# A change to a kernel

A Trainium2 kernel in raw Bass. Each change is traced through the code before it is run; then its result is given, and at the end why.

## The inputs

From the reference program:

~~~python
D_MODEL = 1024
BATCH = 1
SEQ = 256
DEPTH = 2
N_A_LAYERS = DEPTH // 2
N_B_LAYERS = DEPTH - N_A_LAYERS
A_HEADS = 4
A_QK_DIM = D_MODEL // 2 // A_HEADS
A_V_DIM = D_MODEL // A_HEADS
A_CHUNK = 64
GATE_SOFTCAP = 15.0
A_IN_DIM = 2 * A_HEADS * A_QK_DIM + 2 * A_HEADS * A_V_DIM + 2 * A_HEADS
B_GROUPS = ((128, 1), (512, 4), (2048, 16))
N_GROUPS = len(B_GROUPS)
B_HEAD_DIM = 64
B_HEADS = D_MODEL // B_HEAD_DIM
B_BLOCK = 128
REL_BUCKETS = 32
REL_MAX_DIST = 2048
D_FF = 2816
CONV_WIDTH = 3
EPS = 1e-6
kernel_name = "yoco_mlstm_dilated_attn_convffn"
_drawn_inputs = setup_inputs
def setup_inputs(seed: int = 0) -> dict:
    key = jax.random.key(seed)
    ks = jax.random.split(key, 20)
    f32 = jnp.float32
    nrm = lambda k, s, sc: jax.random.normal(k, s, f32) * sc
    att_w = N_GROUPS * B_HEADS * B_HEAD_DIM
    return {
        "x": nrm(ks[0], (BATCH, SEQ, D_MODEL), 1.0),
        "a_norm_g": 1.0 + nrm(ks[1], (N_A_LAYERS, D_MODEL), 0.02),
        "a_w_in": nrm(ks[2], (N_A_LAYERS, D_MODEL, A_IN_DIM), D_MODEL ** -0.5),
        "a_b_if": jnp.concatenate([nrm(ks[3], (N_A_LAYERS, A_HEADS), 0.1),
                                   3.0 + 3.0 * jax.random.uniform(ks[4], (N_A_LAYERS, A_HEADS), f32)], axis=-1),
        "a_hnorm_g": 1.0 + nrm(ks[5], (N_A_LAYERS, A_HEADS, A_V_DIM), 0.02),
        "a_w_out": nrm(ks[6], (N_A_LAYERS, A_HEADS * A_V_DIM, D_MODEL), (A_HEADS * A_V_DIM) ** -0.5),
        "kv_norm_g": 1.0 + nrm(ks[7], (D_MODEL,), 0.02),
        "w_kv": nrm(ks[8], (D_MODEL, 2 * att_w), D_MODEL ** -0.5),
        "b_norm_g": 1.0 + nrm(ks[9], (N_B_LAYERS, D_MODEL), 0.02),
        "b_w_q": nrm(ks[10], (N_B_LAYERS, D_MODEL, att_w), D_MODEL ** -0.5),
        "b_w_out": nrm(ks[11], (N_B_LAYERS, B_HEADS * B_HEAD_DIM, D_MODEL), (B_HEADS * B_HEAD_DIM) ** -0.5),
        "rel_bias": nrm(ks[12], (REL_BUCKETS, N_GROUPS * B_HEADS), 0.5),
        "f_norm_g": 1.0 + nrm(ks[13], (DEPTH, D_MODEL), 0.02),
        "f_w_up": nrm(ks[14], (DEPTH, D_MODEL, 2 * D_FF), D_MODEL ** -0.5),
        "f_conv_w": nrm(ks[15], (DEPTH, CONV_WIDTH, 2 * D_FF), CONV_WIDTH ** -0.5),
        "f_conv_b": nrm(ks[16], (DEPTH, 2 * D_FF), 0.01),
        "f_w_down": nrm(ks[17], (DEPTH, D_FF, D_MODEL), D_FF ** -0.5),
        "final_norm_g": 1.0 + nrm(ks[18], (D_MODEL,), 0.02),
    }
def setup_inputs(seed=0):
    import zlib
    import numpy as np
    out = dict(_drawn_inputs(seed))
    spreads = {}
    factors = {'a_hnorm_g': 4.619,
     'kv_norm_g': 8.0,
     'b_norm_g': 8.0,
     'f_norm_g': 2.861,
     'f_conv_b': 5.929,
     'final_norm_g': 2.901}
    for name, (base, spread) in spreads.items():
        noise = np.random.default_rng([zlib.crc32(name.encode()), seed]).standard_normal(out[name].shape)
        drawn = base * np.exp(spread * noise) if base else spread * noise
        out[name] = __import__('jax').numpy.asarray(drawn.astype(out[name].dtype))
    for name, factor in factors.items():
        out[name] = (out[name] * factor).astype(out[name].dtype)
    return out
~~~

## The kernel

This version passes the check below. Parts that the changes do not touch are left out, as marked.

~~~python
from contextlib import ExitStack
import concourse.bass as bass
import numpy as np
from concourse import mybir
P = 128
D = 1024
S = 256
KD = D // P
NT = S // P
CW = 256
SLOT = KD * CW
RING = 3
AH, DK, DV = 4, 128, 256
FF = 2816
KF = FF // P
PAIRS = FF // CW
NG, BH, DH = 3, 16, 64
HB = CW // DH
NHB = BH // HB
EPS = 1e-6
CAP = 15.0
BUCKETS, MAXD = 32, 2048
GROUPS = ((128, 1), (512, 4), (2048, 16))
DIST = 384
MASKED = -1e30
DOWN_K = ((0, 8), (8, 16), (16, 22))
U_IN, U_AOUT = 0, 12
U_UP0, U_DOWN0 = 16, 38
U_QKV, U_BOUT = 50, 86
U_UP1, U_DOWN1 = 90, 112
U_END = 124
T_IN, T_AOUT = U_IN, U_AOUT
T_UP0, T_DOWN0 = 16, 38
T_QKV, T_BOUT = 42, 78
T_UP1, T_DOWN1 = 82, 104
E_UP0, E_QKV, E_UP1, E_END = 24, 68, 140, 184
WARM = 18
PIECE = 2
SHARE = 7
OB0, OB1 = ((4, 5), (0, 1), (2, 3), (4, 5)), ((0, 1), (2, 3), (4, 5), (0, 1))
HEAD_K = 6
Y_POOL = 5
FB = (2, 3, 0, 1)
PV_BANK = (5, 4)
V_A, V_KV, V_B, V_F0, V_F1, V_FIN, V_HN = range(0, 56, 8)
V_CONV = 56
V_END = V_CONV + 2 * 4 * 2 * KF
BODY = (("q", 1), ("k", 1), ("q", 2), ("k", 2), ("v", 0), ("v", 1), ("v", 2), ("q", 0), ("k", 0))
U_BODY = 52
F32 = mybir.dt.float32
F32R = mybir.dt.float32r
ALU = mybir.AluOpType
ACT = mybir.ActivationFunctionType
def distance_tables():
    dist = 255 - np.arange(DIST)
    exact = BUCKETS // 2
    d = np.maximum(dist, 0)
    ratio = np.log(np.maximum(d, 1) / exact) / np.log(MAXD / exact)
    large = np.minimum(exact + (ratio * (BUCKETS - exact)).astype(np.int64), BUCKETS - 1)
    bucket = np.where(d < exact, d, large)
    onehot = (bucket[None, :] == np.arange(BUCKETS)[:, None]).astype(np.float32)
    mask = np.stack([np.where((dist >= 0) & (dist % dil == 0) & (dist <= win), 0.0, MASKED)
                     for win, dil in GROUPS]).astype(np.float32)
    group = np.repeat(np.eye(NG, dtype=np.float32), BH, axis=1)
    return onehot, mask, group
def build(nc, xT, vectors, b_if, a_w_in, a_w_out, w_kv, b_w_q, b_w_out, rel_bias, f_w_up,
          f_w_down, onehot, mask, group, out):
    ctx = ExitStack()
    with ctx:
        sems = {}
        def sem(name):
            sems[name] = ctx.enter_context(nc.semaphore(name))
            return sems[name]
        at = [(int(nc.sbuf_base) + 63) // 64 * 64]
        def place(name, shape, dt=F32, arena=None):
            cur = at if arena is None else arena
            n = 4
            for s in shape[1:]:
                n *= s
            t = nc.alloc_sbuf_tensor_at(name, shape, dt, offset=cur[0])
            cur[0] += (n + 63) // 64 * 64
            return t
        raw = [place(f"raw{s}", [P, SLOT]) for s in range(RING)]
        whi = [place(f"whi{s}", [P, KD, CW], F32R) for s in range(RING)]
        wlo = [place(f"wlo{s}", [P, KD, CW], F32R) for s in range(RING)]
        X = place("X", [P, KD, S])
        xsA = place("xsA", [P, KD, 2, S], F32R)
        xsB = place("xsB", [P, KD, 2, S], F32R)
        ident = place("ident", [P, P])
        ones = place("ones", [P, P])
        vcols = place("vcols", [P, V_END])
        acc = place("acc", [P, S])
        sqf = place("sqf", [P, S])
        rstd = place("rstd", [P, S + NT])
        bif = place("bif", [AH, 2])
        epsc = place("epsc", [P, 1])
        onec = place("onec", [P, 1])
        wroot = place("wroot", [P, 1])
        base = at[0]
        ar = [base]
        hm = place("hm", [P, AH, 2, S], F32, ar)
        hsq = place("hsq", [P, AH, 2, S], F32, ar)
        wg = place("wg", [P, KD, 2 * AH], F32, ar)
        wg4 = place("wg4", [P, KD, 4, 32], F32R, ar)
        gtmp = place("gtmp", [64, S], F32, ar)
        qk_at = ar[0]
        qT = place("qT", [P, AH, S], F32, ar)
        kT = place("kT", [P, AH, S], F32, ar)
        Vm = place("Vm", [P, NT, AH * DV], F32, ar)
        sig = place("sig", [P, KD, S], F32, ar)
        gz = place("gz", [AH, 2, S], F32, ar)
        gt = place("gt", [AH, 2, S], F32, ar)
        gp = place("gp", [AH, S], F32, ar)
        gl = place("gl", [AH, S], F32, ar)
        gn = place("gn", [AH, S], F32, ar)
        gc = place("gc", [AH, S], F32, ar)
        gm = place("gm", [AH, S], F32, ar)
        gd = place("gd", [AH, S], F32, ar)
        gx = place("gx", [AH, S], F32, ar)
        gones = place("gones", [AH, S], F32, ar)
        sel = place("sel", [64, AH, P], F32, ar)
        selr = place("selr", [64, AH, P], F32R, ar)
        gmx = place("gmx", [64, 2, S], F32R, ar)
        bv = place("bv", [NG * BH, DIST], F32, ar)
        oh = place("oh", [BUCKETS, DIST], F32, ar)
        mk = place("mk", [NG, DIST], F32, ar)
        gs = place("gs", [NG, NG * BH], F32, ar)
        rb = place("rb", [BUCKETS, NG * BH], F32, ar)
        cS = place("cS", [P, NT, AH], F32, ar)
        EE = place("EE", [P, AH, 384], F32, ar)
        SD = place("SD", [P, AH, 384], F32, ar)
        EB = place("EB", [P, AH, S], F32, ar)
# ... lines 133 to 140 left out
        QT = place("QT", [P, NG, 2, S], F32, ar)
        KT = place("KT", [P, NG, 2, S], F32, ar)
        Vh = place("Vh", [P, NT, NG, CW], F32R, ar)
        Vl = place("Vl", [P, NT, NG, CW], F32R, ar)
        PTh = place("PTh", [P, HB, NG, 3, P], F32R, ar)
        PTl = place("PTl", [P, HB, NG, 3, P], F32R, ar)
        Bi = place("Bi", [P, 2, NG, S], F32, ar)
        SB = place("SB", [P, 2, NG * S], F32, ar)
# ... lines 149 to 156 left out
        Y = place("Y", [P, KD, S], F32, ar)
        assert at[0] <= nc.sbuf_usable_end
        bank = [ctx.enter_context(nc.psum_tensor(f"bank{b}", [P, 512], F32)) for b in range(3)]
        s_ps = ctx.enter_context(nc.psum_tensor("banks345", [P, 1536], F32))
        t_ps = ctx.enter_context(nc.psum_tensor("banks67", [P, 1024], F32))
# ... lines 162 to 165 left out
        def sq(q):
            return sqf[:, :] if q == 8 * 5 - 1 else bank[6 + q % 2][:, 0:S]
        bvd = nc.dram_tensor("bias_by_distance", (NG * BH, DIST), F32, kind="Internal")
        raw_in = [sem(f"raw_in{s}") for s in range(RING)]
        hi_done = [sem(f"hi_done{s}") for s in range(RING)]
        lo_done = [sem(f"lo_done{s}") for s in range(RING)]
        w_used = [sem(f"w_used{s}") for s in range(RING)]
        x_in = [sem("x_in0"), sem("x_in1")]
        first_in, first_hi = [[sem(f"{n}{u}") for u in range(2)] for n in ("first_in", "first_hi")]
# ... lines 175 to 215 left out
        block = ctx.enter_context(nc.Block())
        def rnd(n, i=0, step=0):
            return n // RING + i * (step // RING) if step else n // RING
        def ge(eng, s, v):
            if not (isinstance(v, int) and v <= 0):
                eng.wait_ge(s, v)
        def col(c):
            return vcols[:, c:c + 1]
        def head_out(hb, h, part):
            rows = slice((h % 2) * DH, (h % 2 + 1) * DH)
            dst = aTs[rows, bass.ds(hb * 2 + h // 2, 1), part, :]\
                .rearrange("p a (b t) -> p (a b) t", b=NT)
            src = bank[PV_BANK[h // 2]][rows, (h % 2) * S:(h % 2 + 1) * S]\
                .rearrange("p (b t) -> p b t", b=NT)[:, :, ::-1]
            return dst, src
        def n_v(n):
            last, j = divmod(n - U_BODY, 27)
            return last * 18 + 2 * (j - 4)
        def head_of(s):
            return 2 * (s // 4) + s % 2, s // 2 % 2
        def score_out(s):
            w = NG * P * (1 + s // 2 % 2)
            c = s % 2 * (768 if s // 2 % 2 else 512)
            return s_ps[:, c:c + w]
        def in_bank(t):
            return 5 if t == 3 else t % 3
        def qkv_bank(u, c, prologue):
            return 5 if prologue and 2 * u + c == 3 else (2 * u + c) % 3
        def conv_col(layer, tap, ch):
            return vcols[:, bass.ds(ch + (V_CONV + (4 * layer + tap) * 2 * KF), 1)]
        @block.sync
        def _(sp):
            def load(n, i, step, src, nk):
                s = n % RING
                if n >= RING:
                    sp.wait_ge(lo_done[s], rnd(n, i, step))
                sp.dma_start(raw[s][:, 0:nk * CW].rearrange("p (k c) -> p k c", c=CW),
                             src).then_inc(raw_in[s], 16)
            def cols(w, c):
                return w.rearrange("(k p) n -> p k n", p=P)[:, :, bass.ds(c, CW)]
# ... lines 256 to 262 left out
            for half in range(2):
                ks = slice(4 * half, 4 * half + 4)
                sp.dma_start(raw[1][:, half * SLOT // 2:(half + 1) * SLOT // 2]
                             .rearrange("p (k c) -> p k c", c=CW), cols(w_in, CW)[:, ks, :])\
                    .then_inc(raw_in[1] if half else first_in[1], 16)
            for u in range(2, 12):
                if u == 4:
                    sp.wait_ge(share_lo, 1)
                load(U_IN + u, 0, 0, cols(w_in, u * CW), KD)
            for u in range(4):
                load(U_AOUT + u, 0, 0, cols(a_w_out[0], u * CW), KD)
            def ffn(layer, u_up, u_down):
                w = f_w_up[layer]
                def pair(n, i, step, p):
                    load(n, i, step, cols(w, p * CW), KD)
                    load(n + 1, i, step, cols(w, p * CW + FF), KD)
# ... lines 279 to 284 left out
                with sp.Fori(0, 4) as i:
                    for j, (k0, k1) in enumerate(DOWN_K):
                        load(u_down + j, i, 3, wd[:, k0:k1, bass.ds(i * CW, CW)], k1 - k0)
            ffn(0, U_UP0, U_DOWN0)
            def block_unit(n, i, step, hb, kind, g):
                w = b_w_q[0] if kind == "q" else w_kv
                load(n, i, step, cols(w, hb * CW + (g + NG * (kind == "v")) * D), KD)
# ... lines 292 to 300 left out
            ffn(1, U_UP1, U_DOWN1)
            for done, n, k0, k1 in ((yn_done, 2, 0, 2), (yn_done, Y_POOL, 2, Y_POOL),
                                    (yp_done, 2, Y_POOL, Y_POOL + 2),
                                    (yp_done, KD - Y_POOL, Y_POOL + 2, KD)):
                sp.wait_ge(done, n)
                sp.dma_start(out[:, k0:k1, :], Y[:, k0:k1, :]).then_inc(y_out, 16)
            sp.wait_ge(y_out, 16 * 4)
            sp.wait_ge(bv_out, 16)
        @block.gpsimd
        def _(pool):
            g = nc.gpsimd
            g.memset(epsc[:], EPS).then_inc(consts, 1)
            g.memset(ones[:], 1.0).then_inc(consts, 1)
            g.memset(wg4[:, :, :, :].bitcast(F32), 0.0).then_inc(consts, 1)
            g.memset(ident[:], 0.0).then_inc(consts, 1)
            g.memset(gmx[:, :, :].bitcast(F32), 0.0).then_inc(consts, 1)
            g.memset(sel[:], 0.0).then_inc(consts, 1)
            g.memset(onec[:], 1.0).then_inc(consts, 1)
            g.memset(gones[:], 1.0).then_inc(consts, 1)
            pool.wait_ge(consts, 8)
            g.affine_select(out=ident[:], in_=ident[:], compare_op=ALU.not_equal, fill=1.0, base=0,
                            pattern=[[-1, P]], channel_multiplier=1).then_inc(consts, 1)
            for base_ in (0, -32):
                g.affine_select(out=sel[:], in_=sel[:], compare_op=ALU.not_equal, fill=1.0,
                                base=base_, pattern=[[-1, AH], [0, P]], channel_multiplier=1)\
                    .then_inc(consts, 1)
                pool.wait_ge(consts, 10 if base_ == 0 else 11)
            g.tensor_copy(selr[:, :, :], sel[:, :, :]).then_inc(consts, 1)
            def lo(n, i=0, step=0, k0=0):
                s = n % RING
                pool.wait_ge(hi_done[s], rnd(n, i, step) + 1)
                for ka in range(k0 - k0 % PIECE, KD, PIECE):
                    kb, ka = ka + PIECE, max(ka, k0)
                    o = g.tensor_tensor(wlo[s][:, ka:kb, :], raw[s][:, ka * CW:kb * CW]
                                        .rearrange("p (k c) -> p k c", c=CW),
                                        whi[s][:, ka:kb, :].bitcast(F32), ALU.subtract)
                o.then_inc(lo_done[s], 1)
            for n in range(U_IN, 6):
                if n % RING:
                    lo(n, k0=SHARE if n == 1 else 0)
            pool.wait_ge(dm_exp, 2 * AH)
            g.affine_select(out=EE[:, :, 0:S], in_=EE[:, :, 0:S], compare_op=ALU.is_ge, fill=0.0,
                            base=0, pattern=[[0, AH], [1, S]], channel_multiplier=-1)\
                .then_inc(dm_done, 1)
            g.affine_select(out=EE[:, :, S:384], in_=EE[:, :, S:384], compare_op=ALU.is_ge,
                            fill=0.0, base=0, pattern=[[0, AH], [1, P]], channel_multiplier=-1)\
                .then_inc(dm_done, 1)
            with pool.Fori(0, (U_END - 7) // RING) as i:
                for n in (7, 8):
                    lo(n, i, RING)
            pool.wait_ge(rstd_done, 5)
            for k in range(Y_POOL, KD):
                pool.wait_ge(yg_done, k - Y_POOL + 1)
                g.tensor_tensor(Y[:, k, :], Y[:, k, :], rstd[:, 0:S], ALU.mult)\
                    .then_inc(yp_done, 1)
        @block.scalar
        def _(act):
            a = nc.scalar
            def hi(n, i=0, step=0, k0=0, k1=KD):
                s = n % RING
                act.wait_ge(raw_in[s], (rnd(n, i, step) + 1) * 16)
                if n >= RING:
                    act.wait_ge(w_used[s], rnd(n, i, step))
                o = a.activation(whi[s][:, k0:k1, :], raw[s][:, k0 * CW:k1 * CW]
                                 .rearrange("p (k c) -> p k c", c=CW), ACT.Copy)
                if k1 == KD:
                    o.then_inc(hi_done[s], 1)
            def gained(k, sets):
                for dst, gain in sets:
                    a.activation(dst[:, bass.ds(k, 1), 0, :], X[:, bass.ds(k, 1), :], ACT.Copy,
                                 scale=vcols[:, bass.ds(k + gain, 1)]).then_inc(xhi_done, 1)
            def squared(k, q):
                a.activation(sq(q), X[:, bass.ds(k, 1), :].rearrange("p a t -> p (a t)"),
                             ACT.Square).then_inc(sq_done, 1)
            def post(k, q, sets, i=0, dq=0):
                act.wait_ge(x_new, q + i * dq + (1 - KD))
                act.wait_ge(acc_done, q + i * dq - 1)
                gained(k, sets)
                squared(k, q)
            def warm_root():
                a.activation(wroot[:, :], epsc[:, :], ACT.Sqrt).then_inc(warm, 1)
            def root_of(s, width, b):
                act.wait_ge(ss_done, s + 1)
                if s:
                    act.wait_ge(rstd_done, s)
                a.activation(rstd[:, 0:width], bank[b][:, 0:width], ACT.Sqrt, bias=epsc[:, 0:1],
                             scale=1.0 / D).then_inc(root_done, 1)
            def gate(k):
                act.wait_ge(ev_done, 16 + k + 1)
                a.activation(sig[:, k, :], sig[:, k, :], ACT.Sigmoid).then_inc(sig_done, 1)
            def m_hi(k):
                act.wait_ge(hg_done, k + 1)
                a.activation(xsB[:, k, 0, :], hm[:, k // 2, k % 2, :], ACT.Copy)\
                    .then_inc(mhi_done, 1)
            act.dma_start(vcols[:, :], vectors).then_inc(v_in, 16)
            act.wait_ge(consts, 1)
            warm_root()
            act.wait_ge(v_in, 16)
            for half in range(2):
# ... lines 400 to 402 left out
                if half == 0:
                    act.wait_ge(first_in[0], 16)
                    a.activation(whi[0][:, 0:4, :], raw[0][:, 0:4 * CW]
                                 .rearrange("p (k c) -> p k c", c=CW), ACT.Copy)\
                        .then_inc(first_hi[0], 1)
            hi(0, k0=4)
            squared(0, 0)
            squared(1, 1)
            act.wait_ge(first_in[1], 16)
            a.activation(whi[1][:, 0:4, :], raw[1][:, 0:4 * CW]
                         .rearrange("p (k c) -> p k c", c=CW), ACT.Copy).then_inc(first_hi[1], 1)
            for k in (2, 3):
                act.wait_ge(acc_done, k - 1)
                squared(k, k)
            act.dma_start(wg[:, :, :], a_w_in[0].rearrange("(k p) n -> p k n", p=P)
                          [:, :, 12 * CW:12 * CW + 2 * AH]).then_inc(g_in, 16)
            hi(1, k0=4)
            for k in range(4, KD):
                act.wait_ge(acc_done, k - 1)
                squared(k, k)
            act.dma_start(bif[:, :], b_if).then_inc(g_in, 16)
            hi(2)
            root_of(0, S + NT, 7)
# ... lines 426 to 486 left out
            hi(14)
            def projected(u0, q0, sets):
                hi(u0 + 3)
                for u in range(4):
# ... lines 491 to 506 left out
                def first_tap(p, j):
                    g, c = divmod(j, 2)
                    act.wait_ge(ev_done, 4 * p + (e_up + j + 1))
                    ge(act, mul_done if g else silu_done, p + p0)
                    ch = p * 2 + (KF * g + c)
                    a.activation(cb[:, j, :], bank[FB[j]][:, 0:S], ACT.Identity,
                                 scale=conv_col(layer, 2, ch), bias=conv_col(layer, 3, ch))\
                        .then_inc(t1_done, 1)
                def h_hi(p):
                    act.wait_ge(mul_done, p + (p0 + 1))
                    a.activation(hs[:, bass.ds(p * 2, 2), 0, :], hb_, ACT.Copy)\
                        .then_inc(hhi_done, 1)
# ... lines 519 to 553 left out
            def block(i, step, last):
                n0 = U_BODY + (27 if last else 0)
                hb = NHB - 1 if last else i
                def load_bias(h):
                    src = bass.AP(bvd, (hb * HB + h) * DIST, [[1, P], [BH * DIST, NG], [1, S]])
                    act.dma_start(Bi[:, h % 2, :, :], src).then_inc(bi_in[h], 16)
                def soft(s):
                    h, tt = head_of(s)
                    w = NG * P * (1 + tt)
                    act.wait_ge(nmx_done, hb * 8 + (s + 1))
                    a.activation(SB[:, s % 2, 0:w], SB[:, s % 2, 0:w], ACT.Exp,
                                 bias=nmx[:, s:s + 1], accum_out=lsum[:, s:s + 1])\
                        .then_inc(exp_done, 1)
                def v_hi(j, c):
                    if c:
                        act.wait_ge(w_used[(n0 + j) % RING], rnd(n0 + j, i, step) + 1)
                    else:
                        act.wait_ge(tile_done, hb * 9 + (T_QKV + 2 + j + 1))
                    a.activation(Vh[:, c, BODY[j][1], :], bank[(2 * (2 + j) + c) % 3][:, 0:S],
                                 ACT.Copy, scale=rstd[:, S + c:S + c + 1]).then_inc(vhi_done, 1)
                def p_hi(s):
                    h, tt = head_of(s)
                    act.wait_ge(tr_done, hb * 8 + (s + 1))
                    a.activation(PTh[:, h, :, tt:2 * tt + 1, :],
                                 t_ps[:, 0:NG * (1 + tt) * P]
                                 .rearrange("p (g b q) -> p g b q", g=NG, b=1 + tt), ACT.Copy)\
                        .then_inc(pthi_done, 1)
                def a_hi(h):
                    act.wait_ge(pv_done, hb * 2 + (h // 2 + 1))
                    a.activation(*head_out(hb, h, 0), ACT.Copy).then_inc(ahi_done, 1)
# ... lines 584 to 586 left out
                for j in range(4):
                    hi(n0 + j + 3, i, step)
                soft(0)
                for m in range(7):
# ... lines 591 to 595 left out
                    p_hi(m)
                    if m:
                        h0 = (m + 1) % 2 * (KD // 2)
                        hi(n0 + 4 + (m - 1) // 2 + 3, i, step, h0, h0 + KD // 2)
                if not last:
                    hi(n0 + 7 + 3, i, step)
                p_hi(7)
                a_hi(0)
                a_hi(1)
                a_hi(2)
                a_hi(3)
                if not last:
                    hi(n0 + 8 + 3, i, step)
            hi(U_QKV + 3)
            root_of(2, S + NT, 7)
            hi(U_QKV + 4)
            act.wait_ge(rstd_done, 3)
            with act.Fori(0, NHB - 1) as i:
                block(i, 9, False)
            block(0, 0, True)
            projected(U_BOUT, 24, ((xsB, V_F1),))
            ffn(1, U_UP1, E_UP1, U_DOWN1, 32, (), 3)
            for k in range(Y_POOL, KD):
                a.activation(Y[:, k, :], X[:, k, :], ACT.Copy, scale=col(V_FIN + k))\
                    .then_inc(yg_done, 1)
            root_of(4, S, 6)
        @block.vector
        def _(dve):
            v = nc.vector
            def lo(n, i=0, step=0, k0=0, k1=KD):
                if n % RING or n >= U_END:
                    return
                dve.wait_ge(hi_done[0], rnd(n, i, step) + 1)
                o = v.tensor_tensor(wlo[0][:, k0:k1, :],
                                    raw[0][:, k0 * CW:k1 * CW].rearrange("p (k c) -> p k c", c=CW),
                                    whi[0][:, k0:k1, :].bitcast(F32), ALU.subtract)
                if k1 == KD:
                    o.then_inc(lo_done[0], 1)
            def acc_clear(q):
                if q:
                    dve.wait_ge(ss_done, q // 8)
                v.memset(acc[:, :], 0.0).then_inc(acc_zero, 1)
                dve.wait_ge(acc_zero, q // 8 + 1)
            def gained(k, x0, sets, i=0, dq=0):
                for m, (dst, gain) in enumerate(sets):
                    dve.wait_ge(xhi_done, x0 + m + 1 + i * (dq * len(sets)))
                    v.scalar_tensor_tensor(dst[:, bass.ds(k, 1), 1, :], X[:, bass.ds(k, 1), :],
                                           vcols[:, bass.ds(k + gain, 1)],
                                           dst[:, bass.ds(k, 1), 0, :].bitcast(F32),
                                           ALU.mult, ALU.subtract).then_inc(xlo_done, 1)
            def added(q, i=0, dq=0):
                dve.wait_ge(sq_done, q + i * dq + 1)
                ge(dve, acc_done, q + i * dq)
                v.tensor_tensor(acc[:, :], acc[:, :], sq(q), ALU.add)\
                    .then_inc(acc_done, 1)
            def post(k, q, x0, sets, i=0, dq=0):
                gained(k, x0, sets, i, dq)
                if q < 8 * 5 - 1:
                    added(q, i, dq)
            def gated(k):
                dve.wait_ge(sig_done, k + 1)
                dve.wait_ge(hn_done, k // 2 + 1)
                hk = hm[:, k // 2, k % 2, :]
                v.scalar_tensor_tensor(hk, hk, col(V_HN + k), sig[:, k, :], ALU.mult, ALU.mult)\
                    .then_inc(hg_done, 1)
            def m_lo(k):
                dve.wait_ge(mhi_done, k + 1)
                v.tensor_tensor(xsB[:, k, 1, :], hm[:, k // 2, k % 2, :],
                                xsB[:, k, 0, :].bitcast(F32), ALU.subtract).then_inc(mlo_done, 1)
            def rstd_of(s, width):
                dve.wait_ge(root_done, s + 1)
                v.reciprocal(rstd[:, 0:width], rstd[:, 0:width]).then_inc(rstd_done, 1)
                dve.wait_ge(rstd_done, s + 1)
            def complete(c, m, n, i=0, step=0):
                if c:
                    dve.wait_ge(w_used[n % RING], rnd(n, i, step) + 1)
                else:
                    dve.wait_ge(tile_done, m + 1)
            def residual(k, c, m, n, b, i=0, step=0):
                complete(c, m, n, i, step)
                xk = X[:, bass.ds(k, 1), :].rearrange("p a t -> p (a t)")
                v.tensor_tensor(xk, xk, bank[b][:, 0:S], ALU.add).then_inc(x_new, 1)
            acc_clear(0)
            dve.wait_ge(v_in, 16)
            for half in range(2):
# ... lines 681 to 683 left out
                if half == 0:
                    dve.wait_ge(first_hi[0], 1)
                    v.tensor_tensor(wlo[0][:, 0:4, :], raw[0][:, 0:4 * CW]
                                    .rearrange("p (k c) -> p k c", c=CW),
                                    whi[0][:, 0:4, :].bitcast(F32), ALU.subtract)\
                        .then_inc(first_lo, 1)
            lo(0, k0=4)
            for k0, k1, done in ((0, 4, first_hi[1]), (4, SHARE, hi_done[1])):
                added(k0 // 2)
                added(k0 // 2 + 1)
                dve.wait_ge(done, 1)
                o = v.tensor_tensor(wlo[1][:, k0:k1, :], raw[1][:, k0 * CW:k1 * CW]
                                    .rearrange("p (k c) -> p k c", c=CW),
                                    whi[1][:, k0:k1, :].bitcast(F32), ALU.subtract)
            o.then_inc(share_lo, 1)
            for k in range(4, KD):
                added(k)
            rstd_of(0, S + NT)
            dve.wait_ge(wgh_done, 1)
            v.tensor_tensor(wg4[:, :, 2:4, 0:AH], wg[:, :, :].rearrange("p k (j h) -> p k j h", j=2),
                            wg4[:, :, 0:2, 0:AH].bitcast(F32), ALU.subtract).then_inc(wgl_done, 1)
            def head_done(h):
                dve.wait_ge(den_abs, h + 1)
                v.tensor_tensor(den[:, h, :], den[:, h, :], EB[:, h, :], ALU.max)\
                    .then_inc(dmax_done, 1)
                dve.wait_ge(dmax_done, h + 1)
                v.reciprocal(den[:, h, :], den[:, h, :]).then_inc(dinv_done, 1)
                dve.wait_ge(dinv_done, h + 1)
                dve.wait_ge(num_done, h + 1)
                v.tensor_tensor(hm[:, h, :, :],
                                bank[3 + h][:, :].rearrange("p (c t) -> p c t", c=2),
                                den[:, h:h + 1, :].to_broadcast([P, 2, S]), ALU.mult)\
                    .then_inc(hm_done, 1)
            def head_normed(h):
                dve.wait_ge(hroot_done, h // 2 + 1)
                v.reciprocal(hrs[:, h, :], hroot[:, h, :]).then_inc(hrs_done, 1)
                dve.wait_ge(hrs_done, h + 1)
                v.tensor_tensor(hm[:, h, :, :], hm[:, h, :, :],
                                hrs[:, h:h + 1, :].to_broadcast([P, 2, S]), ALU.mult)\
                    .then_inc(hn_done, 1)
            for u in range(12):
# ... lines 725 to 736 left out
                if u == 3:
# ... lines 738 to 752 left out
                    dve.wait_ge(gseq, 5)
                    v.tensor_tensor(gd[:, :], gn[:, :], gm[:, :], ALU.subtract).then_inc(gseq, 1)
                    dve.wait_ge(gseq, 5)
                    v.tensor_copy(gmx[0:AH, 0, :], gm[:, :]).then_inc(gmx_hi, 1)
                    dve.wait_ge(gmx_hi, 1)
                    v.tensor_tensor(gmx[32:32 + AH, 0, :], gm[:, :], gmx[0:AH, 0, :].bitcast(F32),
                                    ALU.subtract).then_inc(gmx_lo, 1)
                    dve.wait_ge(gates_done, 1)
                    v.tensor_copy(gmx[0:AH, 1, :], gx[:, :]).then_inc(gmx_hi, 1)
                    dve.wait_ge(gmx_hi, 2)
                    v.tensor_tensor(gmx[32:32 + AH, 1, :], gx[:, :], gmx[0:AH, 1, :].bitcast(F32),
                                    ALU.subtract).then_inc(gmx_lo, 1)
                if u == 5:
                    dve.wait_ge(ct_done, 1)
                    v.tensor_copy(cS[:, :, :].rearrange("p s h -> p (s h)"),
                                  bank[4][:, 0:NT * AH]).then_inc(cs_done, 1)
                    dve.wait_ge(cs_done, 1)
                    for h in range(AH):
                        dve.wait_ge(mb_done, 2 * (h // 2) + 2)
                        m = bank[5 + h // 2][:, (h % 2) * S:(h % 2 + 1) * S]
                        v.tensor_scalar(EE[:, h, 0:S], m, cS[:, 0, h:h + 1], 0.0,
                                        ALU.subtract, ALU.max).then_inc(ee_done, 1)
                        v.tensor_scalar(EE[:, h, S:384], m[:, P:S], cS[:, 1, h:h + 1], 0.0,
                                        ALU.subtract, ALU.max).then_inc(ee_done, 1)
                if u == 6:
                    for h in range(AH):
# ... lines 779 to 788 left out
                for c in range(2):
                    if (u, c) in ((7, 0), (7, 1), (8, 0), (9, 0)):
                        head_done(((7, 0), (7, 1), (8, 0), (9, 0)).index((u, c)))
                    if (u, c) in ((8, 1), (9, 1), (10, 0), (10, 1)):
                        head_normed(((8, 1), (9, 1), (10, 0), (10, 1)).index((u, c)))
                    t = 2 * u + c
                    complete(c, T_IN + u, U_IN + u)
                    ps = bank[in_bank(t)][:, 0:S]
                    if u < 2:
                        o = v.tensor_tensor(qT[:, 2 * u + c, :], ps, rstd[:, 0:S], ALU.mult)
                    elif u < 4:
                        o = v.tensor_tensor(kT[:, 2 * (u - 2) + c, :], ps, rstd[:, 0:S], ALU.mult)
                    elif u < 8:
                        o = v.tensor_scalar(Vm[:, c, (u - 4) * CW:(u - 3) * CW], ps,
                                            rstd[:, S + c:S + c + 1], None, ALU.mult)
                    else:
                        o = v.tensor_tensor(sig[:, 2 * (u - 8) + c, :], ps, rstd[:, 0:S], ALU.mult)
                    o.then_inc(ev_done, 1)
            for k in (4, 6):
                gated(k)
                gated(k + 1)
                m_lo(k)
                m_lo(k + 1)
            def outproj(u0, t0, q0, x0, sets, banks):
                acc_clear(q0)
                for u in range(4):
                    for c in range(2):
                        residual(2 * u + c, c, t0 + u, u0 + u, banks[u][c])
                    if u == 1:
                        lo(u0 + 3)
                        lo(u0 + 4)
                    for c in range(2):
                        dve.wait_ge(x_new, q0 + 2 * u + c + 1 - KD)
                        post(2 * u + c, q0 + 2 * u + c, x0 + 2 * u + c, sets)
            outproj(U_AOUT, T_AOUT, 8, 8, ((xsA, V_F0),), OB0)
            def ffn(layer, u_up, t_up, u_down, t_down, q0, x0, sets, s):
                f0, p0 = 4 * PAIRS * layer, PAIRS * layer
                def scaled(p, j, n, i, step):
                    g, c = divmod(j, 2)
                    complete(c, p * 2 + (t_up + g), n + g, i, step)
                    u = bank[FB[j]][:, 0:S]
                    v.tensor_tensor(u, u, rstd[:, 0:S], ALU.mult).then_inc(ev_done, 1)
                def taps(p, j):
                    g, c = divmod(j, 2)
                    dve.wait_ge(t1_done, 4 * p + (f0 + j + 1))
                    v.scalar_tensor_tensor(cb[:, j, 1:S], bank[FB[j]][:, 0:S - 1],
                                           conv_col(layer, 1, p * 2 + (KF * g + c)),
                                           cb[:, j, 1:S], ALU.mult, ALU.add).then_inc(cA_done, 1)
                    dve.wait_ge(cA_done, 4 * p + (f0 + j + 1))
                    v.scalar_tensor_tensor(cb[:, j, 2:S], bank[FB[j]][:, 0:S - 2],
                                           conv_col(layer, 0, p * 2 + (KF * g + c)),
                                           cb[:, j, 2:S], ALU.mult, ALU.add).then_inc(cB_done, 1)
                def product(p):
                    dve.wait_ge(silu_done, p + (p0 + 1))
                    dve.wait_ge(cB_done, 4 * p + (f0 + 4))
                    v.tensor_tensor(hb_, gb, cb[:, 2:4, :], ALU.mult).then_inc(mul_done, 1)
                def h_lo(p):
                    dve.wait_ge(hhi_done, p + (p0 + 1))
                    v.tensor_tensor(hs[:, bass.ds(2 * p, 2), 1, :], hb_,
                                    hs[:, bass.ds(2 * p, 2), 0, :].bitcast(F32), ALU.subtract)\
                        .then_inc(hlo_done, 1)
                def pair(n, p, i, step, first):
                    lo(n + 2, i, step)
                    if first:
                        rstd_of(s, S)
# ... lines 854 to 858 left out
                    taps(p, 0)
                    lo(n + 3, i, step)
                    if not first:
                        h_lo(p - 1)
# ... lines 863 to 875 left out
                def column(i, n, ii, step, last):
                    lo(n + 2, ii, step)
                    lo(n + 3, ii, step)
                    m = 6 if last else 0
                    for c in range(2):
                        residual(i * 2 + c, c, i + t_down, n + 2, 4 + c, ii, step)
                    if not last:
                        lo(n + 4, ii, step)
                    for c in range(2):
                        dve.wait_ge(x_new, q0 + m + c + 1 - KD + ii * (0 if last else 2))
                        post(i * 2 + c, q0 + m + c, x0 + (m + c) * len(sets), sets, ii,
                             0 if last else 2)
                    if last:
                        lo(n + 4)
                with dve.Fori(0, 3) as i:
                    column(i, u_down, i, 3, False)
# ... lines 892 to 894 left out
            def block(i, step, last):
                n0 = U_BODY + (27 if last else 0)
                hb = NHB - 1 if last else i
                def evac(j, c):
                    if j < 7 or not last:
                        read_qkv(n0 + j, i, step, hb * 9 + (2 + j), 2 + j, c, *BODY[j])
                def biased(s):
                    h, tt = head_of(s)
# ... lines 903 to 918 left out
                def normed(s):
                    w = NG * P * (1 + head_of(s)[1])
                    dve.wait_ge(exp_done, hb * 8 + (s + 1))
                    v.reciprocal(linv[:, s:s + 1], lsum[:, s:s + 1]).then_inc(linv_done, 1)
                    dve.wait_ge(linv_done, hb * 8 + (s + 1))
                    v.tensor_scalar(SB[:, s % 2, 0:w], SB[:, s % 2, 0:w], linv[:, s:s + 1], None,
                                    ALU.mult).then_inc(p_done, 1)
                def p_lo(s):
                    h, tt = head_of(s)
                    dve.wait_ge(pthi_done, hb * 8 + (s + 1))
                    v.tensor_tensor(PTl[:, h, :, tt:2 * tt + 1, :],
                                    t_ps[:, 0:NG * (1 + tt) * P]
                                    .rearrange("p (g b q) -> p g b q", g=NG, b=1 + tt),
                                    PTh[:, h, :, tt:2 * tt + 1, :].bitcast(F32), ALU.subtract)\
                        .then_inc(ptlo_done, 1)
                def a_lo(h):
                    dve.wait_ge(ahi_done, hb * HB + (h + 1))
                    dst, src = head_out(hb, h, 1)
                    v.tensor_tensor(dst, src, head_out(hb, h, 0)[0].bitcast(F32), ALU.subtract)\
                        .then_inc(alo_done, 1)
                for j in range(4):
                    lo(n0 + j + 2, i, step)
                    evac(j, 0)
                    evac(j, 1)
                biased(0)
                for m in range(7):
                    normed(m)
                    biased(m + 1)
                    if m:
                        h0 = (m + 1) % 2 * (KD // 2)
                        lo(n0 + 4 + (m - 1) // 2 + 2, i, step, h0, h0 + KD // 2)
                    evac(4 + m // 2, m % 2)
                    p_lo(m)
                normed(7)
                evac(7, 1)
                p_lo(7)
                a_lo(0)
                a_lo(1)
                evac(8, 0)
                a_lo(2)
                a_lo(3)
                evac(8, 1)
            def read_qkv(n, i, step, m, u, c, kind, g):
                complete(c, m + T_QKV, n, i, step)
                ps = bank[qkv_bank(u, c, n < U_BODY)][:, 0:S]
                if kind == "q":
                    o = v.scalar_tensor_tensor(
                        QT[:, g, c, :].rearrange("p (a t) -> p a t", a=NT)[:, :, ::-1],
                        ps.rearrange("p (a t) -> p a t", a=NT), DH ** -0.5,
                        rstd[:, 0:S].rearrange("p (a t) -> p a t", a=NT), ALU.mult, ALU.mult)
                elif kind == "k":
                    o = v.tensor_tensor(KT[:, g, c, :], ps, rstd[:, 0:S], ALU.mult)
                else:
                    dve.wait_ge(vhi_done, (n_v(n) + c + 1) + (i * 6 if step else 0))
                    o = v.scalar_tensor_tensor(Vl[:, c, g, :], ps, rstd[:, S + c:S + c + 1],
                                               Vh[:, c, g, :].bitcast(F32), ALU.mult, ALU.subtract)
                o.then_inc(ev_done, 1)
            lo(U_QKV + 2)
            rstd_of(2, S + NT)
            for u in range(2):
                if u:
                    lo(U_QKV + u + 2)
                for c in range(2):
                    read_qkv(U_QKV + u, 0, 0, u, u, c, "qk"[u], 0)
            with dve.Fori(0, NHB - 1) as i:
                block(i, 9, False)
            block(0, 0, True)
# ... lines 986 to 988 left out
            for k in range(Y_POOL):
                v.scalar_tensor_tensor(Y[:, k, :], X[:, k, :], col(V_FIN + k), rstd[:, 0:S],
                                       ALU.mult, ALU.mult).then_inc(yn_done, 1)
        @block.tensor
        def _(pe):
            t_ = nc.tensor
            def three(ps, hi_w, lo_w, hi_x, lo_x, first, last):
                t_.matmul(ps, hi_w, hi_x, start=first, stop=False)
                t_.matmul(ps, hi_w, lo_x, start=False, stop=False)
                return t_.matmul(ps, lo_w, hi_x, start=False, stop=last)
            def unit(n, xs, banks, i=0, step=0, ks=(0, KD), ktot=KD, wait_bank=(), k_wait=None,
                     part=None, token_major=False):
                s = n % RING
                if n:
                    pe.wait_ge(lo_done[s], rnd(n, i, step) + 1)
                k0, k1 = ks
                order = [(k, c) for k in range(k0, k1) for c in range(2)] if k_wait else \
                    [(k, c) for c in range(2) for k in range(k0, k1)]
                if part:
                    order = [(k, c) for k, c in order if part[0] <= k < part[1]]
                for k, c in order:
                    if k_wait and c == 0:
                        k_wait(k)
                    if k == k0 and c < len(wait_bank) and wait_bank[c] is not None:
                        ge(pe, *wait_bank[c])
                    cs = slice(c * P, (c + 1) * P)
                    first, last = k == 0, k == ktot - 1
                    kk = k - k0
                    if token_major:
                        ps = bank[banks[c]][:, 0:CW]
                        t_.matmul(ps, xs[:, k, 0, cs], whi[s][:, kk, :], start=first, stop=False)
                        t_.matmul(ps, xs[:, k, 0, cs], wlo[s][:, kk, :], start=False, stop=False)
                        mm = t_.matmul(ps, xs[:, k, 1, cs], whi[s][:, kk, :], start=False,
                                       stop=last)
                    else:
                        mm = three(bank[banks[c]][:, 0:S], whi[s][:, kk, cs], wlo[s][:, kk, cs],
                                   xs[:, k, 0, :], xs[:, k, 1, :], first, last)
                    if (k, c) == order[-1] and k == k1 - 1:
                        mm.then_inc(w_used[s], 1)
                    elif last:
                        mm.then_inc(tile_done, 1)
            def sums(s, b, tokens):
                pe.wait_ge(acc_done, 8 * (s + 1))
                mm = t_.matmul(bank[b][:, 0:S], ones[:], acc[:, :], start=True, stop=True)
                if tokens:
                    for tt in range(NT):
                        mm = t_.matmul(bank[b][:, S + tt:S + tt + 1], acc[:, tt * P:(tt + 1) * P],
                                       ones[:, 0:1], start=True, stop=True)
                mm.then_inc(ss_done, 1)
            def first_wait(k):
                pe.wait_ge(xlo_done, k + 1)
                if k == 0:
                    pe.wait_ge(first_lo, 1)
                elif k == 4:
                    pe.wait_ge(lo_done[0], 1)
            pe.wait_ge(consts, 2)
            for _ in range(WARM):
                t_.matmul(bank[4][:, 0:P], ones[:], ones[:], start=True, stop=True)
            for u in range(12):
# ... lines 1048 to 1116 left out
                if u in (7, 9):
                    for h in (0, 1) if u == 7 else (2, 3):
# ... lines 1119 to 1122 left out
                        if h % 2:
                            mm.then_inc(hss_done, 1)
            def outproj(u0, e0, xs, k_wait, q0, banks, begun):
                if not begun:
                    unit(u0, xs, banks[0], k_wait=k_wait, part=(0, HEAD_K))
                pe.wait_ge(ev_done, e0)
                unit(u0 + 1, xs, banks[1], part=(0, HEAD_K))
                unit(u0, xs, banks[0], k_wait=k_wait, part=(HEAD_K, KD))
                unit(u0 + 1, xs, banks[1], part=(HEAD_K, KD))
                unit(u0 + 2, xs, banks[2])
                unit(u0 + 3, xs, banks[3], wait_bank=[(x_new, q0 - KD + c + 1) for c in range(2)])
            def ffn(u_up, f0, u_down, p0, xs, x0, q0, s):
                def pair(n, p, i, step, first):
                    for g in range(2):
                        if first:
                            waits = [(x_new, q0 - KD - 3 + 2 * g + c) for c in range(2)]
                        else:
                            waits = [(cB_done, 4 * p + (f0 - 4 + 2 * g + c + 1)) for c in range(2)]
                        unit(n + g, xs, FB[2 * g:2 * g + 2], i, step, wait_bank=waits,
                             k_wait=(lambda k: pe.wait_ge(xlo_done, x0 + k + 1))
                             if first and not g else None)
                        if first and not g:
                            sums(s, 6, False)
# ... lines 1146 to 1158 left out
            def tile_of(n, i, step, ev, u, c, kind, k_wait=None, midway=None):
                s = n % RING
                if c == 0:
                    pe.wait_ge(lo_done[s], rnd(n, i, step) + 1)
                if n != U_QKV + 1:
                    pe.wait_ge(ev_done, ev + (c - 2))
# ... lines 1165 to 1181 left out
            def block(i, step, last):
                n0 = U_BODY + (27 if last else 0)
                hb = NHB - 1 if last else i
                def tile(j, c, midway=None):
                    if j < 7 or not last:
                        tile_of(n0 + j, i, step, hb * 18 + (E_QKV + 2 * (2 + j)), 2 + j, c,
                                BODY[j][0], midway=midway)
                    elif midway:
                        midway()
# ... lines 1191 to 1209 left out
                def turned(s):
                    tt = head_of(s)[1]
                    pe.wait_ge(p_done, hb * 8 + (s + 1))
                    if s:
                        pe.wait_ge(ptlo_done, hb * 8 + s)
                    for b in range(NG * (1 + tt)):
                        mm = t_.transpose(t_ps[:, b * P:(b + 1) * P],
                                          SB[:, s % 2, b * P:(b + 1) * P], ident[:])
                    mm.then_inc(tr_done, 1)
                def mixed(c, midway=None):
# ... lines 1220 to 1233 left out
                    mm.then_inc(pv_done, 1)
                def projected(k0, k1, midway=None):
                    s = U_BOUT % RING
                    pe.wait_ge(lo_done[s], rnd(U_BOUT) + 1)
                    pe.wait_ge(alo_done, HB * (NHB - 1))
                    pe.wait_ge(ev_done, E_UP1)
                    for k in range(k0, k1):
                        if midway and k == k0 + 2:
                            midway()
                        for c in range(2):
                            cs = slice(c * P, (c + 1) * P)
                            three(bank[c][:, 0:S], whi[s][:, k, cs], wlo[s][:, k, cs],
                                  aTs[:, k, 0, :], aTs[:, k, 1, :], k == 0, False)
# ... lines 1247 to 1282 left out
    def cols(a):
        return np.asarray(a).reshape(-1, P).T
# ... lines 1285 to 1298 left out
def kernel(**inputs):
    import concourse.bacc as bacc
    from concourse.bass_utils import run_bass_kernel_spmd
    nc = bacc.Bacc("TRN2", target_bir_lowering=False, num_devices=1)
    arrays = laid_out(inputs)
    args = [nc.dram_tensor(f"in_{n}", a.shape, mybir.dt.from_np(a.dtype), kind="ExternalInput").ap()
            for n, a in arrays.items()]
    out = nc.dram_tensor("out", (P, KD, S), F32, kind="ExternalOutput").ap()
    build(nc, *args, out)
    r = run_bass_kernel_spmd(nc, [{f"in_{n}": a for n, a in arrays.items()}], core_ids=[0])
    return np.ascontiguousarray(r.results[0]["out"].transpose(2, 1, 0).reshape(1, S, D))
~~~

## The check

Each version is built for the chip and then run in the instruction-level simulator with its race detector on. The run must end, and the outputs must be finite and agree with the reference within bounds. A version can fail by a data race, a semaphore race, a deadlock, NaN or inf, wrong values, a read of memory that it has not written, or a refusal by the build. The simulator fills memory that was never written with NaN and refuses most reads of bytes that still belong to an earlier tile.

## Change 1, to the kernel above

~~~diff
--- before.py
+++ after.py
@@ -81,21 +81,21 @@
             cur[0] += (n + 63) // 64 * 64
             return t
         raw = [place(f"raw{s}", [P, SLOT]) for s in range(RING)]
+        vcols = place("vcols", [P, V_END])
+        ident = place("ident", [P, P])
+        bif = place("bif", [AH, 2])
+        epsc = place("epsc", [P, 1])
         whi = [place(f"whi{s}", [P, KD, CW], F32R) for s in range(RING)]
+        onec = place("onec", [P, 1])
+        wroot = place("wroot", [P, 1])
         wlo = [place(f"wlo{s}", [P, KD, CW], F32R) for s in range(RING)]
         X = place("X", [P, KD, S])
+        acc = place("acc", [P, S])
+        sqf = place("sqf", [P, S])
+        ones = place("ones", [P, P])
+        rstd = place("rstd", [P, S + NT])
         xsA = place("xsA", [P, KD, 2, S], F32R)
         xsB = place("xsB", [P, KD, 2, S], F32R)
-        ident = place("ident", [P, P])
-        ones = place("ones", [P, P])
-        vcols = place("vcols", [P, V_END])
-        acc = place("acc", [P, S])
-        sqf = place("sqf", [P, S])
-        rstd = place("rstd", [P, S + NT])
-        bif = place("bif", [AH, 2])
-        epsc = place("epsc", [P, 1])
-        onec = place("onec", [P, 1])
-        wroot = place("wroot", [P, 1])
         base = at[0]
         ar = [base]
         hm = place("hm", [P, AH, 2, S], F32, ar)
@@ -335,9 +335,9 @@
                                         .rearrange("p (k c) -> p k c", c=CW),
                                         whi[s][:, ka:kb, :].bitcast(F32), ALU.subtract)
                 o.then_inc(lo_done[s], 1)
-            for n in range(U_IN, 6):
-                if n % RING:
-                    lo(n, k0=SHARE if n == 1 else 0)
+            lo(1, k0=SHARE)
+            lo(2)
+            lo(5)
             pool.wait_ge(dm_exp, 2 * AH)
             g.affine_select(out=EE[:, :, 0:S], in_=EE[:, :, 0:S], compare_op=ALU.is_ge, fill=0.0,
                             base=0, pattern=[[0, AH], [1, S]], channel_multiplier=-1)\
@@ -346,8 +346,7 @@
                             fill=0.0, base=0, pattern=[[0, AH], [1, P]], channel_multiplier=-1)\
                 .then_inc(dm_done, 1)
             with pool.Fori(0, (U_END - 7) // RING) as i:
-                for n in (7, 8):
-                    lo(n, i, RING)
+                lo(8, i, RING)
             pool.wait_ge(rstd_done, 5)
             for k in range(Y_POOL, KD):
                 pool.wait_ge(yg_done, k - Y_POOL + 1)
@@ -623,14 +622,15 @@
         def _(dve):
             v = nc.vector
             def lo(n, i=0, step=0, k0=0, k1=KD):
-                if n % RING or n >= U_END:
+                s = n % RING
+                if s == 2 or n >= U_END:
                     return
-                dve.wait_ge(hi_done[0], rnd(n, i, step) + 1)
-                o = v.tensor_tensor(wlo[0][:, k0:k1, :],
-                                    raw[0][:, k0 * CW:k1 * CW].rearrange("p (k c) -> p k c", c=CW),
-                                    whi[0][:, k0:k1, :].bitcast(F32), ALU.subtract)
+                dve.wait_ge(hi_done[s], rnd(n, i, step) + 1)
+                o = v.tensor_tensor(wlo[s][:, k0:k1, :],
+                                    raw[s][:, k0 * CW:k1 * CW].rearrange("p (k c) -> p k c", c=CW),
+                                    whi[s][:, k0:k1, :].bitcast(F32), ALU.subtract)
                 if k1 == KD:
-                    o.then_inc(lo_done[0], 1)
+                    o.then_inc(lo_done[s], 1)
             def acc_clear(q):
                 if q:
                     dve.wait_ge(ss_done, q // 8)
@@ -952,6 +952,7 @@
                 normed(7)
                 evac(7, 1)
                 p_lo(7)
+                lo(n0 + 9, i, step)
                 a_lo(0)
                 a_lo(1)
                 evac(8, 0)
~~~

### Trace

1. Hunks in order.
 - Layout: the same constants, scratch tiles and big tiles are placed in a new order. Shapes and names are unchanged, and `base = at[0]` still follows them.
 - Pool start: `lo` for n = 1 (tail), 2, 5. The former n = 4 is dropped.
 - Pool loop: n = 8 + 3i only. The former 7 + 3i is dropped.
 - Vector `lo`: now acts for slots 0 and 1, on `raw[s]`, `whi[s]`, `wlo[s]`, `hi_done[s]`, `lo_done[s]`.
 - Vector `block`: one added `lo(n0 + 9, i, step)` after `p_lo(7)`.

2. Does the layout change overflow or overlap? `place` rounds every tile to 64 bytes and advances one cursor. The set of tiles is the same, so `base` has the same value and the arena behind it does not move. Every tile still owns its range. Closed by `cur[0] += (n + 63) // 64 * 64`.

3. Is the subtraction legal on the vector engine? The operands are SBUF tiles starting at partition 0, so both inputs share a quadrant. The slot 0 form was the same instruction. Legal.

4. Pool coverage. `(U_END - 7) // RING` = 117 // 3 = 39 trips: n = 8, 11, ..., 122. With 2 and 5, that is every slot 2 unit below 124. For n = 1, the vector engine writes rows 0 to 6 (`share_lo`), and Pool writes row 7 with `lo(1, k0=SHARE)` and increments `lo_done[1]` to 1. Slot 2 is complete.

5. The vector engine must now perform every slot 1 unit: 4, 7, ..., 121. A skipped number does not shift harmlessly: `unit` waits `pe.wait_ge(lo_done[s], rnd(n, i, step) + 1)`, and the load of n + 3 waits `lo_done[s]` at `rnd(n + 3)`. The calls are therefore listed.
 - Input units, `for u in range(12)`: the `lo` calls of this loop are in lines left out, so 4, 7, 10 and 13 cannot be confirmed.
 - `outproj(U_AOUT...)`: `lo(u0 + 3)`, `lo(u0 + 4)` give 15 and 16.
 - `pair` from n = 16: `lo(n + 2)`, `lo(n + 3)` give 18, 19, then 20, 21, up to 38, 39 at n = 36. Unit 17 has 17 % 3 = 2, so it is Pool's.
 - `column` from 38: 40, 41, 42; 43 to 45; 46 to 48; last 49, 50, 51.
 - `lo(U_QKV + 2)` = 52 and, at u = 1, 53.
 - `block`, n0 = 52: j = 0..3 gives 54 to 57; m = 1..6 gives 58, 59, 60 in halves; the new line gives 61. Unit 62 is Pool's. The next trip begins at 63.
 - Last block, n0 = 79: 81 to 87, and the new line gives 88.

6. Could the new `lo(n0 + 9)` stall? Scalar runs `hi` on n0 + 9 in its m = 5 and m = 6 halves, before `p_hi(7)`. The vector engine reaches the new line after `p_lo(7)`, which waits for that `p_hi(7)`. So `hi_done[1]` already stands high enough, in the last block too. Closed by `dve.wait_ge(pthi_done, hb * 8 + (s + 1))`.

7. Can slot 1 `lo` overwrite `wlo[1]` while the tensor engine reads it? `hi` waits `w_used[s]` of n - 3 before it writes, and the vector `lo` waits `hi_done[s]`. Ordered.

8. Could newly active calls deadlock by position? `lo(u0 + 4)` in `outproj` is 16, newly active; for u0 = 86 it is 90, already active at the same place, with the same scalar helper `projected`. The place works. `lo(n + 3)` in `column` of layer 1 is 115, 118, 121, newly active before that column's `residual`. Its `hi` order on scalar is left out, so that remains open.

9. The tail after the last block. 88 is done, so `lo_done[1]` = 30 (units 1, 4, ..., 88), given the unseen input calls. `outproj(U_BOUT...)`, whose text is fully visible, calls `lo(89)` (slot 2, returns) and `lo(90)` (slot 0). Then layer 1's first `pair` has n = 90: `lo(92)` returns and `lo(93)` is slot 0. Which call makes 91? 91 % 3 = 1, so Pool no longer does it: its loop now has 89, 92 and so on. The printed calls go from 90 to 92. The layer 0 counterpart, 17, falls in slot 2, so it hides this gap.

10. Could 91 sit in hidden lines of `pair` or `ffn`? Such a call would have been a no-op in both layers of the earlier code (17 and 91 are not multiples of 3), so nothing there needed it. The earlier `block` likewise left out its idle n0 + 9, which is why a line had to be added. Lines 854 to 858 and 863 to 875 are unseen, so this is strong but not certain. On the printed lines 91 is missing.

11. Consequence. In the first layer 1 pair, `unit(n + g, ...)` with g = 1 is unit 91, and the tensor engine waits `lo_done[1]` >= 91 // 3 + 1 = 31 against 30. The next slot 1 increment would come from `lo(94)`, which waits for `hi_done[1]` = 32, hence for raw data of unit 94. Sync's load of 94 waits `lo_done[1]` >= 31. The tensor engine waits on vector, vector on scalar and scalar on the load, while the load waits on the missing increment. The vector engine also needs unit 91's tiles through `complete`. No other increment of `lo_done[1]` exists, so nothing breaks the cycle.

12. Weighing. Layout, Pool's slot 2 and the block's handover close. The missing low half of unit 91 stops the run on every schedule, with no wrong data consumed first because the tensor engine waits for it. The forecast is a hang early in the second conv feed-forward layer; the remaining doubt is an unseen call for 91.

Verdict before the run: it deadlocks (chance of passing: 15 in 100).

### Result

The version deadlocked.

~~~text
DeadlockException: Deadlock detected!
simulate(): machine quiescent with 15 timeline(s) still parked — deadlock:
  Core 0: DVE waits for PE, PE waits for DVE.
  The program has branches, so an instruction said to be still to come may never run.
  Core 0: DVE is stuck at I-3415 (TensorTensor, kernel.py:830): tile_done (Sem132) is 83 and must be >= 84. PE I-7106 (Matmult, kernel.py:999) would add 1, 
~~~

## Trying a fix

Steps 9 to 11 found it: unit 91 has no `lo`. `tile_done` at 83 against 84 is `complete` for `T_UP1` + 1, the first tile of unit 91 in layer 1's first `pair`. `lo(n + 1)` there supplies 91; layer 0's 17 returns.

~~~diff
--- before.py
+++ after.py
@@ -851,4 +851,5 @@
                     lo(n + 2, i, step)
                     if first:
+                        lo(n + 1, i, step)
                         rstd_of(s, S)
                     scaled(p, 0, n, i, step)
~~~

The call raises `lo_done[1]` from 30 to 31 before any wait for unit 91's tiles. All posts precede it, and unit 90 and `sums` need nothing from it, so even a scalar `hi(91)` just after `root_of` would serve. The later printed calls cover 94 to 121 once each. The open risks are the left-out scalar order of `hi(91)` and of 115, 118 and 121 in `column`, where the vector call stands before `residual`. A pass is likely. Chance of passing: 87 in 100.

The patched version passed the check.

The run confirms that the call cures the hang and that the scalar order in the left-out lines allows it before `rstd_of(s, S)`; it was not run on a chip. All of the change stays, Pool's lighter loop included. The reciprocal now stands behind the subtraction of 91. Directly behind `rstd_of(s, S)` would likely serve too. "All posts precede it" rests on left-out calls, and so do the loop trips behind "94 to 121".

## Why change 1 failed

The deciding rule, that a wait whose only increment is missing or queued behind that same wait never ends, comes from the code. Before the change, Pool's `for n in (7, 8)` loop made every slot 1 unit from 7 on, 91 among them, wherever the stages began. A chip would hang too (not run): the Trainium skill's page on debugging hangs names unsatisfiable semaphore waits as a cause.

The trace in hindsight. The forecast of a deadlock was right, and step 9 decided it. One false step: step 11 says "vector on scalar" for the ring. The vector engine stands earlier in program order, in a wait for the tensor engine, and never reaches `lo(94)`. Step 11's closing remark about `complete` names the true wait. Step 10 guessed at left-out lines of `pair`, and the result settles that no earlier call made 91. Step 5 could not see the input loop; that the run came as far as unit 91 settles that 4, 7, 10 and 13 were made. The patched version's pass settles step 8's open order in layer 1's `column` in the simulator.

To carry over. When the work on a ring slot moves from one engine's uniform loop to calls scattered through another engine's stages, list every unit number of that slot across each stage boundary, because calls that returned early before never had to cover it.
